# A change to a kernel

A Trainium2 kernel in raw Bass. Each change is traced through the code before it is run; then its result is given, and at the end why.

## The inputs

From the reference program:

~~~python
D_MODEL = 1024
BATCH = 1
SEQ = 512
DEPTH = 2
DEC_BATCH = 1
DEC_SEQ = 32
PAST_LEN = 512
CHUNK = 64
HEAD_DIM = 64
A_HEADS = 4
A_V = 2 * HEAD_DIM
A_WIDTH = A_HEADS * A_V
B_HEADS = 8
B_WIDTH = B_HEADS * HEAD_DIM
BAND_CHUNKS = 8
BAND_PAST = BAND_CHUNKS * CHUNK
BAND_KEYS = BAND_PAST + CHUNK
REL_CLIP = 128
T5_BUCKETS = 32
T5_MAX_DIST = 128
Q_BLOCK = 128
AB_IN = 3 * A_WIDTH + 3 * B_WIDTH
AB_OUT = A_WIDTH + B_WIDTH
AB_SPLITS = (A_WIDTH, 2 * A_WIDTH, 3 * A_WIDTH, 3 * A_WIDTH + B_WIDTH, 3 * A_WIDTH + 2 * B_WIDTH)
C_HEADS = 4
C_INNER = D_MODEL
C_HEAD_DIM = C_INNER // C_HEADS
C_CONV = 4
C_IN = 2 * C_INNER + 2 * C_HEADS
MLSTM_CHUNK = CHUNK
N_EXPERTS = 64
TOP_K = 8
D_EXPERT = 256
D_SHARED = 256
ROUTE_SCALE = 2.5
MOE_BLOCK = 64
N_AB = (DEPTH + 1) // 2
N_C = DEPTH // 2
EPS = 1e-6
kernel_name = 'hybrid_stream_diffattn_band_mlstm_moe_step'
~~~

The reference program's inputs, by name, type and shape:

~~~text
x_prompt: float32 [1, 512, 1024]
x_sample: float32 [1, 32, 1024]
c_prompt: float32 [1, 1024]
c_sample: float32 [1, 1024]
cache_a_k: float32 [1, 1, 512, 4, 2, 64]
cache_a_v: float32 [1, 1, 512, 4, 128]
cache_b_k: float32 [1, 1, 512, 8, 64]
cache_b_v: float32 [1, 1, 512, 8, 64]
state_c_mem: float32 [1, 1, 4, 256, 256]
state_c_norm: float32 [1, 1, 4, 256]
state_c_max: float32 [1, 1, 4]
state_c_conv: float32 [1, 1, 3, 1024]
norm_g: float32 [2, 2, 1024]
w_mod: float32 [2, 1024, 6144]
b_mod: float32 [2, 6144]
t5_bias: float32 [32, 4]
ab_w_in: float32 [1, 1024, 3072]
ab_qk_g: float32 [1, 4, 64]
ab_lambda: float32 [1, 4, 64]
ab_head_g: float32 [1, 128]
ab_rel_bias: float32 [1, 257, 8]
ab_w_out: float32 [1, 1024, 1024]
c_w_in: float32 [1, 1024, 2056]
c_b_if: float32 [1, 2, 4]
c_conv_w: float32 [1, 4, 1024]
c_conv_b: float32 [1, 1024]
c_w_qkv: float32 [1, 3, 4, 256, 256]
c_head_g: float32 [1, 1024]
c_skip: float32 [1, 1024]
c_w_out: float32 [1, 1024, 1024]
router_w: float32 [2, 1024, 64]
router_b: float32 [2, 64]
exp_w1: float32 [2, 64, 1024, 256]
exp_w3: float32 [2, 64, 1024, 256]
exp_w2: float32 [2, 64, 256, 1024]
sh_w1: float32 [2, 1024, 256]
sh_w3: float32 [2, 1024, 256]
sh_w2: float32 [2, 256, 1024]
~~~

## The kernel

This version passes the check below. Parts that the changes do not touch are left out, as marked.

~~~python
from contextlib import ExitStack
import concourse.bass as bass
import concourse.mybir as mybir
import numpy as np
F32, I32, U32 = mybir.dt.float32, mybir.dt.int32, mybir.dt.uint32
ALU = mybir.AluOpType
ACT = mybir.ActivationFunctionType
AX = mybir.AxisListType.X
P = 128
D = 1024
KT = D // P
TP, TS = 512, 32
T = TP + TS
PAST = 512
CH = 64
NE, DE = 64, 256
EPS = 1e-6
RELS = 768
REL0 = 639
TW = 640
# ... lines 21 to 23 left out
GROUPS = [(0, TP, 0), (TP, TS, 1)]
TH = T // 2
HALVES = [(0, TH, 0), (TH, TH, 512)]
PIECES = [(0, TH, 0, 0), (TH, TP - TH, 512, 0), (TP, TS, 512 + TP - TH, 1)]
def both(tile):
    return tile.rearrange("p (h c) -> p h c", h=2)[:, :, 0:TH]
def halves(row):
    return row.rearrange("p (h c) -> p h c", h=2)
def t5_onehot():
    ends = [8, 12, 16, 23, 32, 46, 64, 91]
    oh = np.zeros((32, RELS), np.float32)
    for i in range(RELS):
# ... lines 36 to 42 left out
        self.nc, self.I, self.O = nc, ins, outs
        self.ctx = ExitStack()
        self.named, self.sems = 0, []
    def sem(self, name):
        self.named += 1
        self.sems.append(self.nc.alloc_semaphore(name=f"{name}_{self.named}"))
        return self.sems[-1]
# ... lines 50 to 53 left out
    def sb(self, name, shape, ctx=None, dtype=F32):
        self.named += 1
        return (ctx or self.ctx).enter_context(self.nc.sbuf_tensor(f"{name}_{self.named}", shape, dtype))
class Chain:
    def __init__(self, eng, sem):
        self.eng, self.sem, self.n = eng, sem, 0
    def __call__(self, ins):
# ... lines 61 to 69 stand in the diff
    g.ident = g.sb("ident", [P, P])
    g.ones = g.sb("ones", [P, P])
    g.halves = g.sb("halves", [P, P])
    g.headsel = g.sb("headsel", [4, 4, P])
    g.flip = g.sb("flip", [P, P])
    g.epsv = g.sb("epsv", [P, 1])
    g.modT = g.sb("modT", [P, 2, 6, KT, 2])
    g.scaleA = g.sb("scaleA", [P, 2, 2, KT, 2])
    g.normg = g.sb("normg", [P, 2, 2, KT])
# ... lines 79 to 94 stand in the diff
        with nc.Block() as block:
            @block.sync
            def _(sp):
                sp.dma_start(cT[:, 0, :], I["c_prompt"].rearrange("a (p k) -> (a p) k", k=KT)).then_inc(small_in, 16)
                sp.dma_start(cT[:, 1, :], I["c_sample"].rearrange("a (p k) -> (a p) k", k=KT)).then_inc(small_in, 16)
                sp.dma_start(bmod[:], I["b_mod"].rearrange("l (m p k) -> p l m k", m=6, k=KT)).then_inc(small_in, 16)
# ... lines 101 to 112 stand in the diff
                step(pool.memset(sc[:], 0.0))
# ... lines 114 to 123 stand in the diff
                step(pool.memset(g.flip[:], 0.0))
                step(pool.affine_select(out=g.flip[:], in_=g.flip[:], compare_op=ALU.not_equal, fill=1.0,
                                        base=1 - P, pattern=[[1, P]], channel_multiplier=1))
# ... lines 127 to 131 left out
                assert step.n == N_CONSTS
            @block.scalar
            def _(act):
                act.wait_ge(small_in, 64)
                act.wait_ge(consts, 1)
                for gr in range(2):
                    act.activation(sc[:, :, gr], cT[:, gr, :], ACT.Silu).then_inc(c_ready, 1)
            @block.tensor
            def _(pe):
                pe.wait_ge(consts, N_CONSTS)
                pe.wait_ge(x_in, 32)
                for i in range(10):
                    tt, half = divmod(i, 2)
# ... lines 145 to 147 left out
                    for j in range(4):
                        last = pe.transpose(g.ps[:, i % 2, j * P:j * P + n],
                                            xtok[0:n, tt, half * 4 + j::KT], g.ident[0:n, 0:n])
# ... lines 151 to 176 stand in the diff
                    tt, half = divmod(i, 2)
                    t0, n = TILES[tt]
                    dve.wait_ge(xt_done, i + 1)
                    dve.tensor_copy(g.xT[:, half * 4:half * 4 + 4, t0:t0 + n],
# ... lines 181 to 206 stand in the diff
        "sq_done", "odd_done", "pair_done", "ss_done", "std_done", "h_half", "vec", "h_done"))
    with ExitStack() as c:
        std, rstd = g.sb("std", [P, T], c), g.sb("rstd", [P, T], c)
        with nc.Block() as block:
# ... lines 211 to 214 left out
            def _(act):
# ... lines 216 to 218 left out
                act.activation(halves(std[:]), both(g.ps[:, 0]), ACT.Sqrt, bias=g.epsv[:], scale=1.0 / D).then_inc(std_done, 1)
                for k in range(KT):
                    act.wait_ge(h_half, 2 * (k + 1))
                    for t0, n, gr in GROUPS:
                        act.activation(g.hT[:, k, t0:t0 + n], g.hT[:, k, t0:t0 + n], ACT.Identity,
                                       bias=g.modT[:, l, 3 * s, k, gr:gr + 1]).then_inc(h_done, 1)
# ... lines 225 to 233 left out
            def _(dve):
# ... lines 235 to 240 left out
                dve.reciprocal(rstd[:], std[:]).then_inc(vec, 1)
                dve.wait_ge(vec, 1)
                for k in range(KT):
                    for t0, n, gr in GROUPS:
                        dve.scalar_tensor_tensor(out=g.hT[:, k, t0:t0 + n], in0=g.xT[:, k, t0:t0 + n],
                                                 scalar=g.scaleA[:, l, s, k, gr:gr + 1], in1=rstd[:, t0:t0 + n],
                                                 op0=ALU.mult, op1=ALU.mult).then_inc(h_half, 1)
                dve.wait_ge(h_done, 2 * KT)
def ab_project(g, a):
    nc, I, O = g.nc, g.I, g.O
    with ExitStack() as c:
# ... lines 252 to 259 left out
        rows = g.sb("rows", [4, RELS], c)
# ... lines 261 to 264 left out
        prod, slab_used, sq_done, ss_done, std_done, qk_out, vec, gains = (g.sem(x) for x in (
# ... lines 266 to 284 left out
        with nc.Block() as block:
            @block.sync
            def _(sp):
# ... lines 288 to 300 left out
                sp.dma_start(g.bias_rows[0:4, :], rows[:]).then_inc(rows_out, 16)
# ... lines 302 to 305 left out
            def _(pe):
                for i in range(16):
# ... lines 308 to 318 left out
                    if i == 0:
                        pe.wait_ge(small_in, 80)
                        pe.matmul(g.ps[0:4, 3, 0:512], t5[:], oh[:, 0:512], start=True, stop=True)
                        pe.matmul(g.ps[0:4, 3, 512:RELS], t5[:], oh[:, 512:RELS], start=True, stop=True).then_inc(row_prod, 1)
                    if j == 3:
                        pe.wait_ge(prod, i + 1)
                        pe.nop().then_inc(slab_used, 1)
# ... lines 326 to 363 left out
            def _(act):
                for i in range(17):
                    if i < 16:
# ... lines 367 to 372 left out
                        act.activation(halves(raw[:, i % 2]), both(g.ps[:, i % 2]), ACT.Copy).then_inc(raw_out, 1)
# ... lines 374 to 403 left out
            def _(dve):
                dve.wait_ge(small_in, 80)
                dve.wait_ge(row_prod, 1)
                dve.tensor_copy(rows[:], g.ps[0:4, 3, 0:RELS]).then_inc(row_out, 1)
                far = REL0 - 128
                dve.tensor_copy(rrows[:, far:far + 257], rel[:]).then_inc(row_out, 1)
                dve.tensor_copy(rrows[:, 0:256], rel[:, 0:1].to_broadcast([8, 256])).then_inc(row_out, 1)
                dve.tensor_copy(rrows[:, 256:far], rel[:, 0:1].to_broadcast([8, far - 256])).then_inc(row_out, 1)
                dve.tensor_scalar(qkgs[:], qkg[:], 0.125, None, ALU.mult).then_inc(gains, 1)
                dve.wait_ge(gains, 1)
                step = Chain(dve, vec)
                for i in range(16):
                    n, j = divmod(i, 4)
# ... lines 417 to 434 left out
                for i in range(10):
                    ab, tt = divmod(i, 5)
# ... lines 437 to 446 left out
def attention(g, a):
    nc, I = g.nc, g.I
    UNITS = [(tt, h) for h in range(12) for tt in (0, 3)] + [(tt, h) for h in range(12) for tt in (1, 2, 4)]
# ... lines 450 to 457 stand in the diff
        rs, ri = g.sb("rs", [P, 4, 2], c), g.sb("ri", [P, 4, 2], c)
# ... lines 459 to 466 stand in the diff
        def width(tt):
            return (tt + 1) * P if tt < 4 else T
        def maps(h):
            return [(h, 0), (h, 64)] if h < 4 else [(4 + (h - 4) // 2, 64 * ((h - 4) % 2))]
        def vcols(h):
            return (h * P, P) if h < 4 else (512 + (h - 4) * 64, 64)
        first, unit_of = [0], []
        for i, (tt, h) in enumerate(UNITS):
            first.append(first[-1] + len(maps(h)))
            unit_of += [i] * len(maps(h))
        with nc.Block() as block:
            @block.sync
            def _(sp):
                rows = g.bias_rows.tensor
                sp.dma_start(bias[:, :, 512:TW], bass.AP(rows, 512, [[1, P], [RELS, 12], [1, TW - 512]])
                             ).then_inc(near_in, 16)
                sp.dma_start(lamp[:], I["ab_lambda"].rearrange("a g d -> a (g d)").to_broadcast([P, 256]).rearrange(
# ... lines 484 to 491 stand in the diff
                pool.memset(bias[CH:P, :, TW - CH:TW], MASKED).then_inc(masked, 1)
            @block.tensor
            def _(pe):
                def scores(i):
                    tt, h = UNITS[i]
                    t0, n = TILES[tt]
                    for m, (f, r) in enumerate(maps(h)):
# ... lines 499 to 501 left out
                        keys = [(0, width(tt), a.kT)] if tt < 4 else [(0, PAST, a.ckT), (PAST, TS, a.kT)]
                        for k0, w, src in keys:
                            last = pe.matmul(g.ps[0:n, s % 2, k0:k0 + w], a.qT[r:r + 64, f, t0:t0 + n],
                                             src[r:r + 64, f, k0:k0 + w], start=True, stop=True)
                        last.then_inc(s_done, 1)
                def turn(i):
                    tt, h = UNITS[i]
                    n = TILES[tt][1]
                    pe.wait_ge(p_ready, i + 1)
                    if i >= 2:
                        pe.wait_ge(pt_out, i - 1)
                        if UNITS[i - 2][0] == 4:
                            pe.wait_ge(pt_out_half, UNITS[i - 2][1] + 1)
                    for b in range(-(-width(tt) // P)):
                        w = min(P, width(tt) - b * P)
                        last = pe.transpose(g.ps[0:w, 2, (i % 2) * 512 + b * n:(i % 2) * 512 + b * n + n],
                                            E[0:n, first[i] % SLOTS, b * P:b * P + w], g.ident[0:n, 0:n])
                    last.then_inc(pt_done, 1)
                def values(i):
                    tt, h = UNITS[i]
                    n = TILES[tt][1]
                    c0, w = vcols(h)
                    pe.wait_ge(pt_out, i + 1)
                    if tt == 4:
                        pe.wait_ge(pt_out_half, h + 1)
                    if i >= 2:
                        pe.wait_ge(o_out, i - 1)
                    nb = -(-width(tt) // P)
                    for b in range(nb):
                        rows = min(P, width(tt) - b * P)
                        v = a.v[0:rows, b, c0:c0 + w] if tt < 4 else (
                            a.cv[0:rows, b, c0:c0 + w] if b < 4 else a.v[0:rows, 4, c0:c0 + w])
# ... lines 534 to 539 stand in the diff
                    if 0 <= i < N:
# ... lines 541 to 546 stand in the diff
                    tt, h = UNITS[i]
                    n, w = TILES[tt][1], width(tt)
                    if i >= 4:
                        act.wait_ge(p_ready, i - 3)
                    for m in range(len(maps(h))):
                        s = first[i] + m
                        act.wait_ge(max_done, s + 1)
                        act.activation(E[0:n, s % SLOTS, 0:w], E[0:n, s % SLOTS, 0:w], ACT.Exp,
                                       bias=neg[0:n, i % 4, m:m + 1], accum_out=rs[0:n, i % 4, m:m + 1]
                                       ).then_inc(exp_done, 1)
                def copy(i):
                    tt, h = UNITS[i]
                    n = TILES[tt][1]
                    act.wait_ge(pt_done, i + 1)
                    if i >= 2:
                        act.wait_ge(o_done, i - 1)
                    for b0, b1, rows in ([(0, tt + 1, P)] if tt < 4 else [(0, 4, P), (4, 5, TS)]):
                        last = act.activation(PT[0:rows, i % 2, b0 * n:b1 * n],
                                              g.ps[0:rows, 2, (i % 2) * 512 + b0 * n:(i % 2) * 512 + b1 * n], ACT.Copy)
                        last.then_inc(pt_out_half if tt == 4 and b0 == 0 else pt_out, 1)
                act.wait_ge(lam_sum, 2)
                act.activation(lamw[:, 2:4], lamw[:, 0:2], ACT.Exp).then_inc(lam_exp, 1)
# ... lines 569 to 574 stand in the diff
            def _(dve):
                step = Chain(dve, vec)
                dve.wait_ge(lam_in, 16)
                for m in range(2):
                    step(dve.tensor_tensor(lpr[:, m], lamp[:, 2 * m], lamp[:, 2 * m + 1], ALU.mult))
                    dve.tensor_reduce(lamw[:, m:m + 1], lpr[:, m], AX, ALU.add).then_inc(lam_sum, 1)
                dve.wait_ge(lam_exp, 1)
                step(dve.tensor_tensor(lamw[:, 4:5], lamw[:, 3:4], lamw[:, 2:3], ALU.subtract))
                step(dve.tensor_scalar(lamw[:, 5:6], lamw[:, 4:5], -LAM_INIT, None, ALU.add))
                dve.wait_ge(masked, 1)
                def add_and_max(i):
                    tt, h = UNITS[i]
                    t0, n = TILES[tt]
# ... lines 588 to 595 stand in the diff
                        s = first[i] + m
# ... lines 597 to 603 stand in the diff
                        dve.tensor_reduce(neg[0:n, i % 4, m:m + 1], E[0:n, s % SLOTS, 0:w], AX, ALU.max,
                                          negate=True).then_inc(max_done, 1)
                def finish(i):
                    tt, h = UNITS[i]
# ... lines 608 to 610 left out
                    if i >= 4:
                        dve.wait_ge(o_out, i - 3)
# ... lines 613 to 621 left out
                                             op0=ALU.mult, op1=ALU.add).then_inc(p_ready, 1)
                def out(i):
                    tt, h = UNITS[i]
                    n = TILES[tt][1]
                    c0, w = vcols(h)
                    dve.wait_ge(o_done, i + 1)
                    dve.wait_ge(p_ready, i + 1)
                    o = g.ps[0:n, 3, (i % 2) * 512:(i % 2) * 512 + w]
                    if h < 4:
                        dve.tensor_copy(a.otok[0:n, tt, c0:c0 + w], o).then_inc(o_out, 1)
                    else:
                        dve.tensor_scalar(a.otok[0:n, tt, c0:c0 + w], o, ri[0:n, i % 4, 0:1], None, ALU.mult
                                          ).then_inc(o_out, 1)
                for i in range(-LEAD, N + 2):
                    if 0 <= i + 1 < N:
# ... lines 637 to 644 stand in the diff
    with ExitStack() as c:
        w = g.sb("w", [P, KT, D], c)
        sq = g.sb("sq", [P, 2, 512], c)
        ss = g.sb("ss", [P, 5, 12], c)
        hg = g.sb("hg", [P, 2], c)
        w_in, hg_in, vec, ss_done, std_done, norm_done, ot_done, oa_out, ob_out, hgs = (g.sem(x) for x in (
            "w_in", "hg_in", "vec", "ss_done", "std_done", "norm_done", "ot_done", "oa_out", "ob_out", "hgs"))
        g.res_prod, g.res_out = g.sem("res_prod"), g.sem("res_out")
        with nc.Block() as block:
# ... lines 654 to 658 left out
            def _(dve):
                step = Chain(dve, vec)
# ... lines 661 to 667 left out
                for tt, (t0, n) in enumerate(TILES):
# ... lines 669 to 671 left out
                    dve.tensor_tensor(o, o, ss[0:n, tt, 8:12].unsqueeze(2).to_broadcast([n, 4, P]), ALU.mult
# ... lines 673 to 679 left out
            def _(act):
                for tt, (t0, n) in enumerate(TILES):
                    act.wait_ge(ss_done, tt + 1)
                    act.activation(ss[0:n, tt, 4:8], ss[0:n, tt, 0:4], ACT.Sqrt, bias=g.epsv[0:n], scale=1.0 / P
                                   ).then_inc(std_done, 1)
                act.wait_ge(hgs, 1)
                for tt, (t0, n) in enumerate(TILES):
                    act.wait_ge(ot_done, 2 * tt + 1)
                    act.activation(a.oT[:, 0:4, t0:t0 + n], g.ps[:, 0, (tt % 2) * 512:(tt % 2) * 512 + 4 * n].rearrange(
                        "p (j t) -> p j t", j=4), ACT.Copy, scale=hg[:, 1:2]).then_inc(oa_out, 1)
            @block.tensor
            def _(pe):
                for tt, (t0, n) in enumerate(TILES):
# ... lines 693 to 696 left out
                    for half in range(2):
# ... lines 698 to 721 left out
        for t0, n, c0, gr in PIECES:
# ... lines 723 to 730 left out
def dispatch(g, l):
    nc, I = g.nc, g.I
    with ExitStack() as c:
        rw, rb, w1, w3, w2 = g.rw, g.rb, g.w1s, g.w3s, g.w2s
        w_in, rb_in, ws_in = g.rw_in, g.rb_in, g.ws_in
        s, sel, z = g.sb("s", [P, 5, NE], c), g.sb("sel", [P, 5, NE], c), g.sb("z", [P, 5, NE], c)
        biased, lgT, fold = g.sb("biased", [P, 5, NE], c), g.sb("lgT", [P, T], c), g.sb("fold64", [P, NE], c)
# ... lines 738 to 746 left out
        half, halfi = g.sb("half", [NE, 2], c), g.sb("halfi", [NE, 2], c, I32)
        mm, late, scol, slot, base, delta, thr, bend = (g.sb(x, [NE, 1], c) for x in (
# ... lines 749 to 759 left out
        eidx, before = g.sb("eidx", [NE, 1], c), g.sb("before", [NE, NE], c)
# ... lines 761 to 764 left out
        lg, lgt, lg_tok, sg, vec, consts, id_col = (g.sem(x) for x in (
# ... lines 766 to 778 left out
        with nc.Block() as block:
# ... lines 780 to 792 left out
            def _(pool):
# ... lines 794 to 796 left out
                for half_row in range(2):
                    step(pool.affine_select(out=fold[:], in_=fold[:], compare_op=ALU.not_equal, fill=1.0,
                                            base=-NE * half_row, pattern=[[-1, NE]], channel_multiplier=1))
# ... lines 800 to 803 left out
                step(pool.affine_select(out=before[:], in_=before[:], compare_op=ALU.is_gt, fill=0.0, base=0,
                                        pattern=[[1, NE]], channel_multiplier=-1))
# ... lines 806 to 813 left out
                step(pool.affine_select(out=twice[:], in_=twice[:], compare_op=ALU.not_equal, fill=1.0, base=0,
                                        pattern=[[1, P]], channel_multiplier=-1))
                step(pool.affine_select(out=twice[:], in_=twice[:], compare_op=ALU.not_equal, fill=1.0, base=-SMALL,
                                        pattern=[[1, P]], channel_multiplier=-1))
# ... lines 818 to 890 left out
            def _(act):
                act.wait_ge(lg, 1)
                act.activation(lgT[:, 0:TH], g.ps[:, 1, 0:TH], ACT.Copy).then_inc(lgt, 1)
                for i in range(10):
                    if i == 2:
# ... lines 896 to 898 left out
                        act.activation(s[0:TS, 4], flat(0)[0:TS, 4 * NE:5 * NE], ACT.Sigmoid).then_inc(sg, 1)
# ... lines 900 to 904 left out
                    act.activation(htok[0:n, tt % 2, half_row * 512:half_row * 512 + 512], flat(5 + i % 2)[0:n, :],
                                   ACT.Copy).then_inc(ht_out, 1)
# ... lines 907 to 917 left out
            def _(dve):
# ... lines 919 to 931 left out
                for n, ts, nt in GRID:
                    dve.tensor_tensor(sel[0:n, ts], z[0:n, ts], biased[0:n, ts], ALU.not_equal).then_inc(sel_done, 1)
# ... lines 934 to 1054 left out
def experts(g, l):
    nc = g.nc
    with ExitStack() as c:
# ... lines 1058 to 1069 left out
        rows, half_rows = g.h_rows[:], g.h_rows.rearrange("r (c d) -> (r c) d", c=2)
# ... lines 1071 to 1087 left out
        with nc.Block() as block:
# ... lines 1089 to 1163 left out
            def _(pe):
# ... lines 1165 to 1188 left out
                def lower_big(q, t, b):
                    pe.wait_ge(down_in[0][b], 16 * t + 16)
                    pe.wait_ge(hidB_done, q + 1)
                    for half in range(2):
                        if not isinstance(q, int) or q > 0:
                            pe.wait_ge(yB_dve if half else yB_act, q)
# ... lines 1195 to 1241 left out
            def _(act):
                def copy_big(q):
                    for half in range(2):
                        act.wait_ge(turnedB, 2 * q + half + 1)
                        act.activation(hgTB[:, half * 4:half * 4 + 4, :], flat(TURN[half]).rearrange(
                            "p (k t) -> p k t", k=4), ACT.Copy).then_inc(hgtB, 1)
# ... lines 1248 to 1258 left out
                def result_big(q):
# ... lines 1260 to 1263 left out
                    act.activation(yB[:, 0:512], flat(Y[0]), ACT.Copy, scale=gateB[:]).then_inc(yB_act, 1)
# ... lines 1265 to 1355 left out
def combine(g, l):
    nc = g.nc
    ORDER = [4, 0, 1, 2, 3]
    with ExitStack() as c:
# ... lines 1360 to 1362 left out
        vec, summed, t_done, res, up1, up3, sil_done, hid_done, down, shared_res = (g.sem(x) for x in (
            "vec", "summed", "t_done", "res", "up1", "up3", "sil_done", "hid_done", "down", "shared_res"))
        with nc.Block() as block:
            @block.sync
            def _(sp):
                pair_rows = g.y_pairs.rearrange("(j t) d -> t j d", j=8)
                for q in range(4):
                    sp.dma_start(ys[q * TS:(q + 1) * TS], pair_rows[TP:T, :, q * 256:(q + 1) * 256]).then_inc(ys_in, 16)
# ... lines 1371 to 1455 left out
def moe(g, l):
    with ExitStack() as c:
# ... lines 1458 to 1462 left out
        with ExitStack() as cw:
# ... lines 1464 to 1466 left out
            with ExitStack() as c1:
                g.rw, g.rb = g.sb("rw", [P, KT, NE], c1), g.sb("rb", [P, NE], c1)
                g.rw_in, g.rb_in, g.ws_in = g.sem("rw_in"), g.sem("rb_in"), g.sem("ws_in")
                def first_loads(sp):
                    sp.dma_start(g.rw[:], g.I["router_w"][l].rearrange("(p k) e -> p k e", k=KT)).then_inc(g.rw_in, 16)
                    sp.dma_start(g.rb[:], g.I["router_b"][l:l + 1, :].to_broadcast([P, NE])).then_inc(g.rb_in, 16)
# ... lines 1473 to 1479 left out
def store(g):
    nc, O = g.nc, g.O
    with ExitStack() as c:
        y = g.sb("y", [P, 5, D], c)
        t_done, t_out, y_out = g.sem("t_done"), g.sem("t_out"), g.sem("y_out")
        with nc.Block() as block:
            @block.tensor
            def _(pe):
                for i in range(10):
                    tt, half = divmod(i, 2)
# ... lines 1490 to 1497 left out
            def _(dve):
                for i in range(10):
                    tt, half = divmod(i, 2)
# ... lines 1501 to 1516 left out
def c_project(g, a):
    nc, I, O = g.nc, g.I, g.O
    with ExitStack() as c:
# ... lines 1520 to 1529 left out
        prod, xc_out, o_out, gate_prod, gate_out, zero, vec, conv_done, xconv_done = (g.sem(x) for x in (
            "prod", "xc_out", "o_out", "gate_prod", "gate_out", "zero", "vec", "conv_done", "xconv_done"))
        with nc.Block() as block:
            @block.sync
            def _(sp):
                with nc.allow_non_contiguous_dma(reason="four maxima"):
                    sp.dma_start(mx4[:], I["state_c_max"][0].rearrange("a h -> h a")).then_inc(mx_in, 16)
                sp.dma_start(mxb[:], I["state_c_max"][0].to_broadcast([P, 4])).then_inc(mx_in, 16)
# ... lines 1538 to 1557 left out
            def _(pe):
# ... lines 1559 to 1565 left out
                for i in range(16):
# ... lines 1567 to 1569 left out
                    if i >= 2:
                        if i - 2 < 8:
                            pe.wait_ge(xc_out, 3 * (i - 1))
                        else:
                            pe.wait_ge(o_out, i - 9)
# ... lines 1575 to 1597 left out
            def _(act):
# ... lines 1599 to 1601 left out
                act.activation(af[:], af[:], ACT.Ln, bias=g.ones[0:4, 0:1]).then_inc(ln_done, 1)
                for i in range(16):
# ... lines 1604 to 1609 left out
                    else:
                        act.activation(halves(a.og[:, i - 8]), both(g.ps[:, i % 2]), ACT.Sigmoid).then_inc(o_out, 1)
# ... lines 1612 to 1614 left out
                    if 4 <= i < 8:
                        act.wait_ge(bc_done, 2 * (i - 4) + 2)
                        act.activation(halves(a.EB[:, i - 4]), both(g.ps[:, 3]), ACT.Copy).then_inc(eb_out, 1)
                    if i == 7:
# ... lines 1619 to 1621 left out
                        for h in range(4):
                            act.activation(a.ws[:, 0:4, h], a.uT[:, 0:4, h], ACT.Exp, bias=a.NB[:, h, TP - 1:TP]
                                           ).then_inc(w_done, 1)
                            act.activation(a.ws[0:TS, 4, h:h + 1], a.uT[0:TS, 4, h:h + 1], ACT.Exp,
                                           bias=a.NB[0:TS, h, T - 1:T]).then_inc(w_done, 1)
# ... lines 1627 to 1637 left out
            def _(dve):
# ... lines 1639 to 1663 left out
                dve.tensor_copy(a.uT[0:TS, 4, :], g.ps[0:TS, 3, 16:20]).then_inc(ut_out, 1)
# ... lines 1665 to 1684 left out
    nc, I = g.nc, g.I
# ... lines 1686 to 1742 left out
def c_attend(g, a):
    nc, I = g.nc, g.I
    with ExitStack() as c:
# ... lines 1746 to 1755 left out
        state_in, trid, vec, nb_done, diag_done, w_done, s_done, a_done, qi_done, nd_done, den_out, num_out, hc_done = (
            g.sem(x) for x in ("state_in", "trid", "vec", "nb_done", "diag_done", "w_done", "s_done", "a_done",
                               "qi_done", "nd_done", "den_out", "num_out", "hc_done"))
        KQ = [(0, 0), (1, 0), (2, 0), (2, LEN[2]), (2, LEN[2] + LEN[3])]
# ... lines 1760 to 1762 left out
        def kq_part(j):
            bank, c0 = KQ[j]
# ... lines 1765 to 1767 left out
        with nc.Block() as block:
# ... lines 1769 to 1775 left out
            def _(pool):
                pool.memset(tri[:], 0.0).then_inc(trid, 1)
                pool.wait_ge(trid, 1)
                pool.affine_select(out=tri[:], in_=tri[:], compare_op=ALU.is_ge, fill=MASKED, base=0,
                                   pattern=[[1, P]], channel_multiplier=-1).then_inc(trid, 1)
# ... lines 1781 to 1820 left out
            def _(act):
                def weights(h):
# ... lines 1823 to 1825 left out
                    for j in range(4):
                        act.activation(W[:, OFF[j]:OFF[j] + P], diag[:, j], ACT.Exp, bias=a.uT[:, j, h:h + 1]
                                       ).then_inc(w_done, 1)
                        if j < 3:
                            act.activation(W[:, OFF[j] + P:OFF[j] + LEN[j]], a.NB[:, h, (j + 1) * P:TP], ACT.Exp,
                                           bias=a.uT[:, j, h:h + 1]).then_inc(w_done, 1)
                    act.activation(WS[:], diag[0:TS, 4, 0:TS], ACT.Exp, bias=a.uT[0:TS, 4, h:h + 1]).then_inc(w_done, 1)
# ... lines 1833 to 1842 left out
            def _(dve):
# ... lines 1844 to 1882 left out
                dve.tensor_copy(nb[:], a.nrm[:].unsqueeze(2).to_broadcast([P, 8, P])).then_inc(nb_done, 1)
# ... lines 1884 to 1891 left out
def c_finish(g, a):
    nc, I, O = g.nc, g.I, g.O
    with ExitStack() as c:
# ... lines 1895 to 1909 left out
        with nc.Block() as block:
# ... lines 1911 to 1944 left out
            def _(pe):
# ... lines 1946 to 1953 left out
                for h in range(4):
# ... lines 1955 to 1960 left out
                    for gr in range(2):
                        tiles = range(4) if gr == 0 else [4]
                        for d in range(2):
                            bank = g.ps[:, 2 * gr + d, (h % 2) * 512:(h % 2) * 512 + 257]
# ... lines 1965 to 2033 left out
def mlstm(g):
    with ExitStack() as c:
# ... lines 2036 to 2040 left out
        a.uT, a.ws, a.inter = g.sb("uT", [P, 5, 4], c), g.sb("ws", [P, 5, 4], c), g.sb("inter", [P, 4, TS], c)
        a.NB, a.EB = g.sb("NB", [P, 4, T], c), g.sb("EB", [P, 4, T], c)
        with ExitStack() as c1:
# ... lines 2044 to 2047 left out
            def first_loads(sp):
# ... lines 2049 to 2051 left out
                with g.nc.allow_non_contiguous_dma(reason="small parameters and conv rows, turned"):
                    sp.dma_start(a.wg[:], g.I["c_w_in"][0, :, 2 * D:2 * D + 8].rearrange("(p k) n -> p k n", k=KT)
# ... lines 2054 to 2066 left out
        a.ktok, a.vtok = g.sb("ktok", [P, 5, D], c), g.sb("vtok", [P, 5, D], c)
# ... lines 2068 to 2071 left out
            c_attend(g, a)
        c_finish(g, a)
class Layer0:
    pass
# ... lines 2076 to 2083 stand in the diff
            a.v, a.cv = g.sb("v", [P, 5, D], c), g.sb("cv", [P, 4, D], c)
            with ExitStack() as c1:
                a.ring = g.sb("ring", [P, 2, KT, 512], c1)
                a.ring_in = [g.sem("ring_in0"), g.sem("ring_in1")]
                a.qkg, a.rel = g.sb("qkg", [P, 4], c1), g.sb("rel", [8, 257], c1)
                a.oh, a.t5 = g.sb("oh", [32, RELS], c1), g.sb("t5", [32, 4], c1)
                a.small_in = g.sem("small_in")
                def first_loads(sp):
# ... lines 2092 to 2094 left out
                    with g.nc.allow_non_contiguous_dma(reason="small parameters, turned"):
                        for half in range(2):
                            sp.dma_start(a.qkg[64 * half:64 * half + 64, :], g.I["ab_qk_g"][0].rearrange("g d -> d g")
# ... lines 2098 to 2103 left out
            with ExitStack() as c2:
                a.otok = g.sb("otok", [P, 5, D], c2)
# ... lines 2106 to 2115 left out
_INS = ['x_prompt', 'x_sample', 'c_prompt', 'c_sample', 'cache_a_k', 'cache_a_v', 'cache_b_k', 'cache_b_v',
        'state_c_mem', 'state_c_norm', 'state_c_max', 'state_c_conv', 'norm_g', 'w_mod', 'b_mod', 't5_bias',
# ... lines 2118 to 2120 left out
_OUTS = [('y_prompt', (1, TP, D)), ('y_sample', (1, TS, D)),
         ('a_k_prompt', (1, 1, TP, 4, 2, 64)), ('a_v_prompt', (1, 1, TP, 4, 128)),
         ('a_k_sample', (1, 1, TS, 4, 2, 64)), ('a_v_sample', (1, 1, TS, 4, 128)),
         ('b_k_prompt', (1, 1, TP, 8, 64)), ('b_v_prompt', (1, 1, TP, 8, 64)),
         ('b_k_sample', (1, 1, TS, 8, 64)), ('b_v_sample', (1, 1, TS, 8, 64)),
         ('mem_prompt', (1, 1, 4, 256, 256)), ('norm_prompt', (1, 1, 4, 256)), ('max_prompt', (1, 1, 4)),
         ('conv_prompt', (1, 1, 3, D)),
         ('mem_sample', (1, 1, 4, 256, 256)), ('norm_sample', (1, 1, 4, 256)), ('max_sample', (1, 1, 4)),
         ('conv_sample', (1, 1, 3, D))]
# ... lines 2130 to 2146 left out
~~~

## The check

Each version is built for the chip and then run in the instruction-level simulator with its race detector on. The run must end, and the outputs must be finite and agree with the reference within bounds. A version can fail by a data race, a semaphore race, a deadlock, NaN or inf, wrong values, a read of memory that it has not written, or a refusal by the build. The simulator fills memory that was never written with NaN and refuses most reads of bytes that still belong to an earlier tile.

## Change 1, to the kernel above

~~~diff
--- before.py
+++ after.py
@@ -61,9 +61,12 @@
         self.n += 1
         ins.then_inc(self.sem, 1)
         self.eng.wait_ge(self.sem, self.n)
-N_CONSTS = 17
-def setup(g):
-    nc, I = g.nc, g.I
+N_CONSTS = 14
+NSLAB = 12
+EARLY = 2
+CHUNKS = KT // 2
+def fixed(g):
+    nc = g.nc
     g.ps = g.ctx.enter_context(nc.psum_tensor("ps", [P, 4, 1024], F32))
     g.xT = g.sb("xT", [P, KT, T])
     g.hT = g.sb("hT", [P, KT, T])
@@ -79,16 +82,19 @@
     dram = lambda n, s: nc.dram_tensor(n, s, F32, kind="Internal").ap()
     g.bias_rows = dram("bias_rows", [12, RELS])
     g.h_rows, g.y_pairs = dram("h_rows", [T, D]), dram("y_pairs", [8 * PAIR_ROWS, D])
+def setup(g, early):
+    nc, I = g.nc, g.I
+    g.sc = g.sb("sc", [P, KT, 32], early)
+    g.sel = g.sb("sel", [P, 4, 2], early)
+    g.bmod = g.sb("bmod", [P, 2, 6, KT], early)
     with ExitStack() as c:
         xtok = g.sb("xtok", [P, 5, D], c)
         cT = g.sb("cT", [P, 2, KT], c)
-        sc = g.sb("sc", [P, KT, 32], c)
-        fold = g.sb("fold", [P, 2], c)
-        bmod = g.sb("bmod", [P, 2, 6, KT], c)
-        slab = g.sb("slab", [P, 3, KT, D], c)
-        mrow = g.sb("mrow", [P, 2, D], c)
+        sc, bmod = g.sc, g.bmod
+        slab = g.sb("slab", [P, EARLY, KT, D], c)
+        mrow = g.sb("mrow", [P, EARLY, 256], c)
         small_in, x_in, consts, c_ready = g.sem("small_in"), g.sem("x_in"), g.sem("consts"), g.sem("c_ready")
-        slab_in = [g.sem(f"slab_in{i}") for i in range(3)]
+        slab_in = [[g.sem(f"slab_in{i}{h}") for h in range(2)] for i in range(EARLY)]
         mod_done, mrow_out, turn_done, mod_out, vec = (g.sem(x) for x in (
             "mod_done", "mrow_out", "turn_done", "mod_out", "vec"))
         xt_done, xt_out = g.sem("xt_done"), g.sem("xt_out")
@@ -101,12 +107,11 @@
                 sp.dma_start(g.normg[:], I["norm_g"].rearrange("l s (p k) -> p l s k", k=KT)).then_inc(small_in, 16)
                 sp.dma_start(xtok[:, 0:4, :], I["x_prompt"][0].rearrange("(t p) d -> p t d", p=P)).then_inc(x_in, 16)
                 sp.dma_start(xtok[0:TS, 4, :], I["x_sample"][0]).then_inc(x_in, 16)
-                for i in range(12):
-                    l, m = divmod(i, 6)
-                    if i >= 3:
-                        sp.wait_ge(mod_done, i - 2)
-                    sp.dma_start(slab[:, i % 3], I["w_mod"][l, :, m * D:(m + 1) * D].rearrange(
-                        "(p k) n -> p k n", k=KT)).then_inc(slab_in[i % 3], 16)
+                for i in range(EARLY):
+                    for h in range(2):
+                        ks = slice(4 * h, 4 * h + 4)
+                        sp.dma_start(slab[:, i, ks], I["w_mod"][0, :, i * D:(i + 1) * D].rearrange(
+                            "(p k) n -> p k n", k=KT)[:, ks]).then_inc(slab_in[i][h], 16)
             @block.gpsimd
             def _(pool):
                 step = Chain(pool, consts)
@@ -114,10 +119,9 @@
                 step(pool.memset(g.ident[:], 0.0))
                 step(pool.affine_select(out=g.ident[:], in_=g.ident[:], compare_op=ALU.not_equal, fill=1.0, base=0,
                                         pattern=[[-1, P]], channel_multiplier=1))
-                step(pool.memset(fold[:], 0.0))
-                for q in range(4):
-                    step(pool.affine_select(out=fold[:], in_=fold[:], compare_op=ALU.not_equal, fill=1.0,
-                                            base=-32 * q, pattern=[[-1, 2]], channel_multiplier=1))
+                step(pool.memset(g.sel[:], 0.0))
+                step(pool.affine_select(out=g.sel[:], in_=g.sel[:], compare_op=ALU.not_equal, fill=1.0, base=0,
+                                        pattern=[[-32, 4], [-1, 2]], channel_multiplier=1))
                 step(pool.memset(g.headsel[:], 0.0))
                 step(pool.affine_select(out=g.headsel[:], in_=g.headsel[:], compare_op=ALU.not_equal, fill=1.0,
                                         base=0, pattern=[[-1, 4], [0, P]], channel_multiplier=1))
@@ -151,26 +155,15 @@
                     last.then_inc(xt_done, 1)
                 pe.wait_ge(c_ready, 2)
                 pe.wait_ge(xt_out, 10)
-                for i in range(13):
-                    if i < 12:
-                        pe.wait_ge(slab_in[i % 3], 16 * (i // 3 + 1))
-                        if i >= 2:
-                            pe.wait_ge(mrow_out, i - 1)
-                        for half in range(2):
-                            for r in range(2):
-                                for q in range(4):
-                                    last = pe.matmul(g.ps[32 * q:32 * q + 32, 2 + i % 2, half * 512:half * 512 + 512],
-                                                     sc[:, 4 * r + q, :], slab[:, i % 3, 4 * r + q, half * 512:half * 512 + 512],
-                                                     start=(r == 0), stop=(r == 1))
-                        last.then_inc(mod_done, 1)
-                    if i >= 1:
-                        pe.wait_ge(mrow_out, i)
-                        if i >= 2:
-                            pe.wait_ge(mod_out, i - 1)
-                        for j in range(KT):
-                            last = pe.matmul(g.ps[:, 0, 2 * j:2 * j + 2], mrow[:, (i - 1) % 2, j::KT], fold[:],
-                                             start=True, stop=True)
-                        last.then_inc(turn_done, 1)
+                for i in range(EARLY):
+                    for k in range(KT):
+                        if k % 4 == 0:
+                            pe.wait_ge(slab_in[i][k // 4], 16)
+                        last = mod_product(g, pe, g.ps[:, 2 + i, 0:256], slab[:, i, k], k)
+                    last.then_inc(mod_done, 1)
+                for i in range(EARLY):
+                    pe.wait_ge(mrow_out, i + 1)
+                    mod_turn(g, pe, g.ps[:, i, 0:2 * KT], mrow[:, i]).then_inc(turn_done, 1)
             @block.vector
             def _(dve):
                 for i in range(10):
@@ -181,26 +174,34 @@
                                     g.ps[:, i % 2, 0:4 * P].rearrange("p (j t) -> p j t", j=4)[:, :, 0:n]
                                     ).then_inc(xt_out, 1)
                 dve.wait_ge(small_in, 64)
-                for i in range(13):
-                    if i < 12:
-                        dve.wait_ge(mod_done, i + 1)
-                        if i >= 2:
-                            dve.wait_ge(turn_done, i - 1)
-                        dve.tensor_copy(mrow[:, i % 2], g.ps[:, 2 + i % 2, :]).then_inc(mrow_out, 1)
-                    if i >= 1:
-                        l, m = divmod(i - 1, 6)
-                        dve.wait_ge(turn_done, i)
-                        dve.tensor_tensor(g.modT[:, l, m], g.ps[:, 0, 0:2 * KT].rearrange("p (j c) -> p j c", c=2),
-                                          bmod[:, l, m, :].unsqueeze(2).to_broadcast([P, KT, 2]), ALU.add
-                                          ).then_inc(mod_out, 1)
-                dve.wait_ge(mod_out, 12)
-                for l in range(2):
-                    for s in range(2):
-                        dve.scalar_tensor_tensor(
-                            out=g.scaleA[:, l, s], in0=g.modT[:, l, 1 + 3 * s], scalar=1.0,
-                            in1=g.normg[:, l, s, :].unsqueeze(2).to_broadcast([P, KT, 2]),
-                            op0=ALU.add, op1=ALU.mult).then_inc(vec, 1)
-                dve.wait_ge(vec, 4)
+                for i in range(EARLY):
+                    dve.wait_ge(mod_done, i + 1)
+                    dve.tensor_copy(mrow[:, i], g.ps[:, 2 + i, 0:256]).then_inc(mrow_out, 1)
+                for i in range(EARLY):
+                    dve.wait_ge(turn_done, i + 1)
+                    mod_bias(g, dve, i, g.ps[:, i, 0:2 * KT]).then_inc(mod_out, 1)
+                dve.wait_ge(mod_out, EARLY)
+                scale_rows(g, dve, 0, 0).then_inc(vec, 1)
+                dve.wait_ge(vec, 1)
+def mod_product(g, pe, out, row, k):
+    for q in range(4):
+        last = pe.matmul(out[32 * q:32 * q + 32], g.sc[:, k, :], row[:, 256 * q:256 * q + 256],
+                         start=(k == 0), stop=(k == KT - 1))
+    return last
+def mod_turn(g, pe, out, mrow):
+    for j in range(KT):
+        for q in range(4):
+            last = pe.matmul(out[32 * q:32 * q + 32, 2 * j:2 * j + 2], mrow[:, j::KT], g.sel[:, q, :],
+                             start=True, stop=True)
+    return last
+def mod_bias(g, dve, i, turned):
+    l, m = divmod(i, 6)
+    return dve.tensor_tensor(g.modT[:, l, m], turned.rearrange("p (j c) -> p j c", c=2),
+                             g.bmod[:, l, m, :].unsqueeze(2).to_broadcast([P, KT, 2]), ALU.add)
+def scale_rows(g, dve, l, s):
+    return dve.scalar_tensor_tensor(
+        out=g.scaleA[:, l, s], in0=g.modT[:, l, 1 + 3 * s], scalar=1.0,
+        in1=g.normg[:, l, s, :].unsqueeze(2).to_broadcast([P, KT, 2]), op0=ALU.add, op1=ALU.mult)
 def adaln(g, l, s, prefetch):
     nc = g.nc
     sq_done, odd_done, pair_done, ss_done, std_done, h_half, vec, h_done = (g.sem(x) for x in (
@@ -450,8 +451,17 @@
     N = len(UNITS)
     LEAD = 3
     SLOTS = KT
+    RING = 3
+    LATER = NSLAB - EARLY
+    chunk_at = [2 + (4 * x) // 3 for x in range(CHUNKS * LATER)]
+    slab_at = chunk_at[CHUNKS - 1::CHUNKS]
     with ExitStack() as c:
-        bias, bias_s = g.sb("bias", [P, 12, TW], c), g.sb("bias_s", [TS, 12, T], c)
+        bias = g.sb("bias", [P, 12, TW], c)
+        modw = g.sb("modw", [P, RING, 2, D], c)
+        mrow = g.sb("mrow", [P, 256], c)
+        modw_in = [g.sem(f"modw_in{i}") for i in range(RING)]
+        modw_used, mod_done, mrow_out, turn_done, mod_out, scaled = (g.sem(x) for x in (
+            "modw_used", "mod_done", "mrow_out", "turn_done", "mod_out", "scaled"))
         E = g.hT
         PT = g.sb("PT", [P, 2, 512], c)
         neg = g.sb("neg", [P, 4, 2], c)
@@ -459,8 +469,8 @@
         lamp = g.sb("lamp", [P, 4, 64], c)
         lamw = g.sb("lamw", [P, 8], c)
         lpr = g.sb("lpr", [P, 2, 64], c)
-        near_in, far_in, bias_s_in, lam_in, masked, lam_sum, lam_exp, vec = (g.sem(x) for x in (
-            "near_in", "far_in", "bias_s_in", "lam_in", "masked", "lam_sum", "lam_exp", "vec"))
+        near_in, far_in, lam_in, masked, lam_sum, lam_exp, vec = (g.sem(x) for x in (
+            "near_in", "far_in", "lam_in", "masked", "lam_sum", "lam_exp", "vec"))
         s_done, add_done, max_done, exp_done, p_ready, pt_done, pt_out, pt_out_half, o_done, o_out = (
             g.sem(x) for x in ("s_done", "add_done", "max_done", "exp_done", "p_ready", "pt_done", "pt_out",
                                "pt_out_half", "o_done", "o_out"))
@@ -484,8 +494,13 @@
                     "p (g d) -> p g d", g=4)).then_inc(lam_in, 16)
                 sp.dma_start(bias[:, :, 0:512], bass.AP(rows, 0, [[1, P], [RELS, 12], [1, 512]])
                              ).then_inc(far_in, 16)
-                sp.dma_start(bias_s[:], bass.AP(rows, P - TS, [[1, TS], [RELS, 12], [1, T]])
-                             ).then_inc(bias_s_in, 16)
+                for x in range(CHUNKS * LATER):
+                    l, m = divmod(EARLY + x // CHUNKS, 6)
+                    k = 2 * (x % CHUNKS)
+                    if x >= RING:
+                        sp.wait_ge(modw_used, x - RING + 1)
+                    sp.dma_start(modw[:, x % RING], I["w_mod"][l, :, m * D:(m + 1) * D].rearrange(
+                        "(p k) n -> p k n", k=KT)[:, k:k + 2]).then_inc(modw_in[x % RING], 16)
             @block.gpsimd
             def _(pool):
                 pool.wait_ge(near_in, 16)
@@ -534,6 +549,23 @@
                         last = pe.matmul(g.ps[0:n, 3, (i % 2) * 512:(i % 2) * 512 + w], PT[0:rows, i % 2, b * n:b * n + n],
                                          v, start=(b == 0), stop=(b == nb - 1))
                     last.then_inc(o_done, 1)
+                def mod_rows(x):
+                    y, c = divmod(x, CHUNKS)
+                    pe.wait_ge(modw_in[x % RING], 16 * (x // RING + 1))
+                    if c == 0 and y >= 2:
+                        pe.wait_ge(mrow_out, y - 1)
+                    for k in range(2):
+                        last = mod_product(g, pe, g.ps[:, 3, (y % 2) * 512 + P:(y % 2) * 512 + P + 256],
+                                           modw[:, x % RING, k], 2 * c + k)
+                    last.then_inc(modw_used, 1)
+                    if c == CHUNKS - 1:
+                        pe.wait_ge(modw_used, x + 1)
+                        pe.nop().then_inc(mod_done, 1)
+                def mod_fold(y):
+                    pe.wait_ge(mrow_out, y + 1)
+                    if y >= 1:
+                        pe.wait_ge(mod_out, y)
+                    mod_turn(g, pe, g.ps[:, 3, 384:384 + 2 * KT], mrow).then_inc(turn_done, 1)
                 for i in range(-LEAD, N + 1):
                     if i + LEAD < N:
                         scores(i + LEAD)
@@ -541,6 +573,12 @@
                         turn(i)
                     if i >= 1:
                         values(i - 1)
+                    for y in range(LATER):
+                        if slab_at[y] + 2 == i:
+                            mod_fold(y)
+                    for x in range(CHUNKS * LATER):
+                        if chunk_at[x] == i:
+                            mod_rows(x)
             @block.scalar
             def _(act):
                 def exp(i):
@@ -569,6 +607,13 @@
                 for i in range(-LEAD, N):
                     if i >= 0:
                         copy(i)
+                    for y in range(LATER):
+                        if slab_at[y] + 1 == i:
+                            act.wait_ge(mod_done, y + 1)
+                            if y >= 1:
+                                act.wait_ge(turn_done, y)
+                            act.activation(mrow[:], g.ps[:, 3, (y % 2) * 512 + P:(y % 2) * 512 + P + 256], ACT.Copy
+                                           ).then_inc(mrow_out, 1)
                     if i + LEAD < N:
                         exp(i + LEAD)
             @block.vector
@@ -588,8 +633,6 @@
                     w = width(tt)
                     if tt > 0:
                         dve.wait_ge(far_in, 16)
-                    if tt == 4:
-                        dve.wait_ge(bias_s_in, 16)
                     if i >= 4:
                         dve.wait_ge(exp_done, first[i - 3])
                     for m in range(len(maps(h))):
@@ -597,7 +640,7 @@
                         dve.wait_ge(s_done, s + 1)
                         if s >= SLOTS:
                             dve.wait_ge(pt_done, unit_of[s - SLOTS] + 1)
-                        b = bias[0:n, h, 512 - t0:512 - t0 + w] if tt < 4 else bias_s[:, h, :]
+                        b = bias[0:n, h, 512 - t0:512 - t0 + w] if tt < 4 else bias[0:n, h, P - TS:TW]
                         dve.tensor_tensor(E[0:n, s % SLOTS, 0:w], g.ps[0:n, s % 2, 0:w], b, ALU.add
                                           ).then_inc(add_done, 1)
                         dve.wait_ge(add_done, s + 1)
@@ -637,8 +680,16 @@
                         finish(i + 1)
                     if 0 <= i - 2 < N:
                         out(i - 2)
+                    for y in range(LATER):
+                        if slab_at[y] + 4 == i:
+                            dve.wait_ge(turn_done, y + 1)
+                            mod_bias(g, dve, EARLY + y, g.ps[:, 3, 384:384 + 2 * KT]).then_inc(mod_out, 1)
                     if i + LEAD < N:
                         add_and_max(i + LEAD)
+                dve.wait_ge(mod_out, LATER)
+                for l, s in ((0, 1), (1, 0), (1, 1)):
+                    scale_rows(g, dve, l, s).then_inc(scaled, 1)
+                dve.wait_ge(scaled, 3)
                 dve.wait_ge(o_out, N)
 def ab_merge(g, a):
     nc, I = g.nc, g.I
@@ -2076,8 +2127,9 @@
 def program(nc, ins, outs):
     g = Program(nc, ins, outs)
     with g.ctx:
-        setup(g)
+        fixed(g)
         with ExitStack() as c:
+            setup(g, c)
             a = Layer0()
             a.qT, a.kT = g.sb("qT", [P, 8, T], c), g.sb("kT", [P, 8, T], c)
             a.ckT = g.sb("ckT", [P, 8, PAST], c)
~~~

### Trace

1. The diff, in order.
- `N_CONSTS` goes 17 to 14; `NSLAB`, `EARLY`, `CHUNKS` are new; `fixed` is split from `setup`.
- `sc` and `bmod` move to a context that lives through layer 0's attention half, and `sel` is new there. `slab` shrinks to 2 slots and `mrow` to `[P, 2, 256]`; `slab_in` becomes 2x2 semaphores.
- SP loads slabs 0 and 1 in halves. Pool builds `g.sel` in place of `fold`.
- PE and DVE in `setup` handle two slabs, with PSUM `ps[:, 2+i, 0:256]` and `ps[:, i, 0:16]`.
- Helpers `mod_product`, `mod_turn`, `mod_bias`, `scale_rows` are new.
- `attention` drops `bias_s` and its semaphore. It adds `modw`, `mrow`, nine semaphores, SP chunk loads, PE `mod_rows`/`mod_fold`, an ACT copy, a DVE bias add, and the final scales. PSUM: `ps[:, 3, (y%2)*512+128 : +256]` and `ps[:, 3, 384:400]`.
- The sample bias is read as `bias[0:n, h, P - TS:TW]`.
- `program` calls `fixed(g)`, then `setup(g, c)`.

2. Constants. The old fold took 1 + 4 = 5 steps and the new sel takes 2, so 17 - 3 = 14, which matches `N_CONSTS = 14`. The affine value is p - 32q - c, and the fill of 1 lands at p = 32q + c. That is the row where `mod_product` puts group c of quarter q.

3. Layout of the turned rows. `mrow[:, j::KT]` has 32 columns, j + 8r. For quarter q the global column is 256q + j + 8r = 8(32q + r) + j, so partition 32q + r holds k = j. This agrees with the `(p k)` layout of `bmod`. The output slices start at partitions 0, 32, 64, 96, which are legal column tiles.

4. Setup ordering. Products go to banks 4 and 6 and turned values to banks 0 and 2. `pe.wait_ge(xt_out, 10)` frees banks 0 and 2. DVE copies after `mod_done`, and PE turns after `mrow_out, i + 1`. Each product group is alone in its bank, with one start per quadrant at k = 0. `dve.wait_ge(mod_out, EARLY)` precedes `scale_rows(g, dve, 0, 0)`, which reads `modT[:, 0, 1]`, row 1, already written. The first `adaln` needs rows 0 and 1 only. Closed.

5. Space in attention, bytes per partition. xT and hT 34816, four [P,P] 2048, headsel 2048, epsv 4, modT 768, scaleA 256, normg 128: 40068. Early 1024 + 32 + 384 = 1440: 41508. qT, kT, ckT, v, cv 88064: 129572. otok 20480: 150052. bias 30720: 180772. modw 24576 and mrow 1024: 206372. PT 4096: 210468. neg, rs, ri 96; lamp 1024; lamw 32; lpr 512: 212132. The usable size of about 208 KiB is about 212,800, so the visible total fits by about 700 bytes. Tensors on left-out lines and padding cannot be added. In `ab_project` the growth is 1440 bytes.

6. Sample bias. The old `bias_s[q, c]` is rows[96 + q + c]. The new `bias[q, 96 + c]` is rows[q + 96 + c], the same. The mask touches partitions 64 and up, while the sample uses 0 to 31. The near part is covered by `dve.wait_ge(masked, 1)` and the far part by `dve.wait_ge(far_in, 16)`.

7. Chunk schedule. `chunk_at` is 2, 3, 4, 6, 7, 8, 10, ..., and the last, x = 39, is 2 + 52 = 54. N is 24 + 36 = 60. Slab 0 completes at i = 6 and slab 9 at 54. ACT then acts at 55, PE folds at 56, and DVE adds at 58; the loops end at 59, 60 and 61. All ten slabs are handled.

8. Can the waits close a cycle? For y = 0: PE chunk 3 at 6, ACT copy at 7, fold at 8, DVE at 10. `mod_fold(1)` is at 14 (x = 7 is at 11, slab_at 11, plus 2 gives 13; corrected in the next line).
Correction: the fold of slab 1 is at 13, and it needs DVE iteration 10, which needs PE iteration 8. SP needs `modw_used, x - 2`, given by an earlier chunk. Middle trip x = 20: slot 2, wait 16 * 7 = 112, the seventh load of that slot. The last, x = 39: slot 0, wait 224, the fourteenth. No cycle appears.

9. Byte ordering. `mrow` is overwritten after `turn_done, y`. `ps[:, 3, 384:400]` is rewritten after `mod_out, y`. A product range is reused for y >= 2 after `mrow_out, y - 1`. Bytes of different uses are disjoint, since the attention outputs take columns 0 to 127 of each bank. As bytes these orderings close; the banks are still open.

10. Do the written-bits survive between chunks? Slab 0 accumulates in `ps[:, 3, 128:384]`, bank 6, over i = 2, 3, 4, 6, starting only at `start=(k == 0)`.
- i = 2: `values(1)` goes to bank 7, then `mod_rows(0)` puts k = 0, 1 in bank 6.
- i = 3: `values(2)` writes `g.ps[0:n, 3, 0:w]`, bank 6, with `start=(b == 0)`. UNITS[2] is tt = 0, n = 128, so all four quadrants are written. The Trainium skill's PSUM page states that such a start clears the bits of the whole 2 KiB bank on every quadrant written, not just the columns addressed.
- `mod_rows(1)` then issues k = 2 with start=False onto columns 128 to 383 whose bits are clear. It overwrites; the k = 0, 1 sum is lost.
- i = 4: `values(3)` uses bank 7, and k = 4, 5 add.
- i = 5: `values(4)` starts in bank 6 and clears again; at i = 6, k = 6 overwrites and k = 7 adds.
The row copied out holds k = 6, 7 only. This is slab m = 2 of layer 0, the gate that follows attention. PE issues these matmuls in one queue and they complete in program order, so no schedule avoids it. Nothing becomes NaN: the lost terms are simply absent.

11. Does slab 1 fare better? It uses bank 7 at i = 7, 8, 10, 11. `values(7)` at i = 8 starts in bank 7 before chunk 5, and `values(9)` at i = 10 before chunk 6. The same loss recurs. The shift, scale and gate rows of the MoE half and of layer 1 are all damaged.

12. Do the reverse clears hurt attention? `mod_rows` starts after `values(i - 1)` has finished its own group, and `mod_fold` likewise. The attention sums are complete by then.

13. Are two engines in one bank ordered? After `values(2)`, DVE `out(2)` reads bank 6 once `o_done` is 3, while PE may run `mod_rows(1)` in bank 6 after waiting only on `modw_in`. The ACT copy of slab 0 also reads bank 6 with later `values` unordered. On the chip these accesses could collide by bank and quadrant. The bytes are disjoint, so whether the checker flags it depends on its tracking banks or on actual overlap.

14. Weighing. On the chip, by the PSUM page, the cleared written-bits are certain on every schedule and leave finite, wrong modulation rows that feed every later output. The unordered same-bank accesses are a second real fault and the main rival, reported earlier if the detector works by bank. Space is a tight third. The forecast is wrong values from the accumulation groups broken by `values`.

Verdict before the run: it gives wrong values (chance of passing: 6 in 100).

### Result

The version failed with a data race.

~~~text
PsumBankConflict: PSUM bank conflict (core 0): DVE READ(ps) and the earlier PE WRITE(ps) both use PSUM bank 6, partitions 0-31, and nothing orders them: the earlier instruction is PE instruction #642 and engine DVE is only synchronized with PE instructions through #634.
Prior Instruction I-1507 :  PE Matmult wait:S[modw_in0_94]>=16 out=[dt.float32@ps_set+3200:[[4096, 32], [1, 256]]] in=[dt.float32@modw_92_set:[[6144, 128], [1, 256]], dt.float32@sc_12_set:[[256, 128], [1, 32]]] start_tensor_calc=True stop_tensor_calc=False tile_size=(128, 32) tile_position=(0, 0) 
Current Instruction I-3520 : DVE TensorCopy wait:S[p_ready_121]>=1 out=[dt.float32@otok_90_set:[[5120, 128], [1, 128]]] in=[dt.float32@ps_set+3072:[[4096, 128], [1, 128]]]  update:S[o_out_126]++1
~~~

## Trying a fix

Step 13's fault, one turn earlier: DVE `out(0)` (`p_ready` at least 1) reads bank 6 at 3072; `mod_rows(0)`, PE #642, writes 3200; DVE is synchronized through #634. Modulation needs its own bank with ordered stages, which also cures step 10's cleared bits.

~~~diff
--- before.py
+++ after.py
@@ -454,5 +454,5 @@
     RING = 3
     LATER = NSLAB - EARLY
-    chunk_at = [2 + (4 * x) // 3 for x in range(CHUNKS * LATER)]
+    chunk_at = [6 * (x // CHUNKS) + x % CHUNKS for x in range(CHUNKS * LATER)]
     slab_at = chunk_at[CHUNKS - 1::CHUNKS]
     with ExitStack() as c:
@@ -540,6 +540,6 @@
                     if tt == 4:
                         pe.wait_ge(pt_out_half, h + 1)
-                    if i >= 2:
-                        pe.wait_ge(o_out, i - 1)
+                    if i >= 1:
+                        pe.wait_ge(o_out, i)
                     nb = -(-width(tt) // P)
                     for b in range(nb):
@@ -547,5 +547,5 @@
                         v = a.v[0:rows, b, c0:c0 + w] if tt < 4 else (
                             a.cv[0:rows, b, c0:c0 + w] if b < 4 else a.v[0:rows, 4, c0:c0 + w])
-                        last = pe.matmul(g.ps[0:n, 3, (i % 2) * 512:(i % 2) * 512 + w], PT[0:rows, i % 2, b * n:b * n + n],
+                        last = pe.matmul(g.ps[0:n, 3, 0:w], PT[0:rows, i % 2, b * n:b * n + n],
                                          v, start=(b == 0), stop=(b == nb - 1))
                     last.then_inc(o_done, 1)
@@ -553,8 +553,8 @@
                     y, c = divmod(x, CHUNKS)
                     pe.wait_ge(modw_in[x % RING], 16 * (x // RING + 1))
-                    if c == 0 and y >= 2:
-                        pe.wait_ge(mrow_out, y - 1)
+                    if c == 0 and y >= 1:
+                        pe.wait_ge(mod_out, y)
                     for k in range(2):
-                        last = mod_product(g, pe, g.ps[:, 3, (y % 2) * 512 + P:(y % 2) * 512 + P + 256],
+                        last = mod_product(g, pe, g.ps[:, 3, 512:768],
                                            modw[:, x % RING, k], 2 * c + k)
                     last.then_inc(modw_used, 1)
@@ -566,5 +566,5 @@
                     if y >= 1:
                         pe.wait_ge(mod_out, y)
-                    mod_turn(g, pe, g.ps[:, 3, 384:384 + 2 * KT], mrow).then_inc(turn_done, 1)
+                    mod_turn(g, pe, g.ps[:, 3, 768:768 + 2 * KT], mrow).then_inc(turn_done, 1)
                 for i in range(-LEAD, N + 1):
                     if i + LEAD < N:
@@ -613,5 +613,5 @@
                             if y >= 1:
                                 act.wait_ge(turn_done, y)
-                            act.activation(mrow[:], g.ps[:, 3, (y % 2) * 512 + P:(y % 2) * 512 + P + 256], ACT.Copy
+                            act.activation(mrow[:], g.ps[:, 3, 512:768], ACT.Copy
                                            ).then_inc(mrow_out, 1)
                     if i + LEAD < N:
@@ -670,5 +670,5 @@
                     dve.wait_ge(o_done, i + 1)
                     dve.wait_ge(p_ready, i + 1)
-                    o = g.ps[0:n, 3, (i % 2) * 512:(i % 2) * 512 + w]
+                    o = g.ps[0:n, 3, 0:w]
                     if h < 4:
                         dve.tensor_copy(a.otok[0:n, tt, c0:c0 + w], o).then_inc(o_out, 1)
@@ -682,7 +682,7 @@
                         out(i - 2)
                     for y in range(LATER):
-                        if slab_at[y] + 4 == i:
+                        if slab_at[y] + 3 == i:
                             dve.wait_ge(turn_done, y + 1)
-                            mod_bias(g, dve, EARLY + y, g.ps[:, 3, 384:384 + 2 * KT]).then_inc(mod_out, 1)
+                            mod_bias(g, dve, EARLY + y, g.ps[:, 3, 768:768 + 2 * KT]).then_inc(mod_out, 1)
                     if i + LEAD < N:
                         add_and_max(i + LEAD)
~~~

Attention outputs keep bank 6, each waiting for the previous read; modulation alone uses bank 7, ordered product, ACT copy, fold, DVE read, next slab. The new waits risk deadlock, but each PE turn needs only DVE work of the same iteration, which needs earlier PE turns. The last slab ends at PE 57, ACT 58, PE 59, DVE 60, inside all loops. Space is unchanged; left-out lines are the remaining risk. Chance of passing: 88 in 100.

The patched version passed the check.

The pass shows that the waits end and the new bank split satisfies the check; it was not run on a chip. The patch cures the fault, giving up two-bank buffering of attention outputs and of product rows. The forecast's "needs only DVE work" is false: `values` also waits `pt_out`, and `mod_fold` waits `mrow_out`, both from ACT, and `mod_rows` waits `modw_in` from the loads of SP. The wait on `mod_out` inside `mod_fold` is now redundant and could go. No hunk was tested alone.

## Why change 1 failed

The deciding rule is that two engines must be ordered whenever they share a PSUM bank and quadrant, even at different bytes; the Trainium skill's PSUM page says so. Before the change only attention outputs used this pair of banks here, and `pe.wait_ge(o_out, i - 1)` ordered each reuse.

A run on a chip could go wrong: the page reports error 1004 and mostly wrong data for colliding readers whenever the accesses overlap in time.

The trace in hindsight. Step 14 went wrong. It ranked the cleared bits first because step 13 left open whether the checker "flags it depends on its tracking banks or on actual overlap". The result counts the conflict as a data race, and disjoint bytes settle nothing. Step 13 also picked a later pair, although the same reasoning at i = 2 gives one before the first clearing at i = 3. Step 8 has a slip that does not change its conclusion: DVE iteration 10 runs `out(8)` before the bias add, and so needs `values(8)` at PE iteration 9, not 8.

Steps 10 and 11 hold by the code and the page, but their wrong sums were not seen in a run. The patched version does not have that fault: `values` stays out of bank 7, and the fold of a slab starts there only after that slab's products are complete and copied. Step 12 asked only about attention sums. It missed that `mod_fold(1)` at i = 13 also starts in bank 6 while slab 2, begun at i = 12, is open.

To carry over. When a new access is placed in spare columns of a PSUM bank already in use, list every other engine's access to that bank and quadrant, and check that waits, direct or through another engine, order each pair from the first trip on. Check separately which `start=True` clears bits of a group left open there.
